# A change to a kernel

A Trainium2 kernel in Tile. Each change is traced through the code before it is run; then its result is given, and at the end why.

## The inputs

From the reference program:

~~~python
D_MODEL = 1024
BATCH = 1
SEQ = 1024
DEPTH = 1
ATTN_HEADS = 8
ATTN_KV_HEADS = 2
ATTN_HEAD_DIM = 64
ATTN_GROUP = ATTN_HEADS // ATTN_KV_HEADS
WINDOW = 128
ATTN_BLOCK = WINDOW
ATTN_Q_WIDTH = ATTN_HEADS * ATTN_HEAD_DIM
ATTN_KV_WIDTH = ATTN_KV_HEADS * ATTN_HEAD_DIM
MLSTM_HEADS = 4
MLSTM_QK_DIM = 64
MLSTM_V_DIM = 128
MLSTM_QK_WIDTH = MLSTM_HEADS * MLSTM_QK_DIM
MLSTM_V_WIDTH = MLSTM_HEADS * MLSTM_V_DIM
MLSTM_CHUNK = 128
CONV_WIDTH = 4
D_FF = -(-(8 * D_MODEL) // (3 * 256)) * 256
NORM_EPS = 1e-6
SPLIT_SIZES = (ATTN_Q_WIDTH, ATTN_KV_WIDTH, ATTN_KV_WIDTH,
               2 * MLSTM_QK_WIDTH, MLSTM_V_WIDTH,
               MLSTM_V_WIDTH, MLSTM_HEADS, MLSTM_HEADS,
               D_MODEL, D_MODEL)
IN_WIDTH = sum(SPLIT_SIZES)
kernel_name = "hybrid_swa_sink_alibi_mlstm_gated_swiglu"
_drawn_inputs = setup_inputs
def setup_inputs(seed: int = 0) -> dict:
    key = jax.random.key(seed)
    ks = jax.random.split(key, 20)
    f32 = jnp.float32
    def nrm(k, shape, scale):
        return jax.random.normal(k, shape, f32) * scale
    return {
        "x": nrm(ks[0], (BATCH, SEQ, D_MODEL), 1.0),
        "norm1_g": 1.0 + nrm(ks[1], (DEPTH, D_MODEL), 0.02),
        "w_in": nrm(ks[2], (DEPTH, D_MODEL, IN_WIDTH), D_MODEL ** -0.5),
        "conv_w": nrm(ks[3], (DEPTH, CONV_WIDTH, 2 * MLSTM_QK_WIDTH), CONV_WIDTH ** -0.5),
        "conv_b": nrm(ks[4], (DEPTH, 2 * MLSTM_QK_WIDTH), 0.01),
        "i_bias": nrm(ks[5], (DEPTH, MLSTM_HEADS), 0.1),
        "f_bias": jnp.linspace(3.0, 6.0, MLSTM_HEADS, dtype=f32)[None, :] + nrm(ks[6], (DEPTH, MLSTM_HEADS), 0.1),
        "mlstm_norm_g": 1.0 + nrm(ks[7], (DEPTH, MLSTM_V_WIDTH), 0.02),
        "attn_sinks": nrm(ks[8], (DEPTH, ATTN_HEADS), 0.5),
        "w_attn_branch": nrm(ks[9], (DEPTH, ATTN_Q_WIDTH, D_MODEL), ATTN_Q_WIDTH ** -0.5),
        "w_mlstm_branch": nrm(ks[10], (DEPTH, MLSTM_V_WIDTH, D_MODEL), MLSTM_V_WIDTH ** -0.5),
        "w_out": nrm(ks[11], (DEPTH, D_MODEL, D_MODEL), D_MODEL ** -0.5),
        "norm2_g": 1.0 + nrm(ks[12], (DEPTH, D_MODEL), 0.02),
        "w_ffn_gate": nrm(ks[13], (DEPTH, D_MODEL, D_FF), D_MODEL ** -0.5),
        "w_ffn_up": nrm(ks[14], (DEPTH, D_MODEL, D_FF), D_MODEL ** -0.5),
        "w_ffn_down": nrm(ks[15], (DEPTH, D_FF, D_MODEL), D_FF ** -0.5),
        "final_norm_g": 1.0 + nrm(ks[16], (D_MODEL,), 0.02),
    }
def setup_inputs(seed=0):
    import zlib
    import numpy as np
    out = dict(_drawn_inputs(seed))
    spreads = {}
    factors = {'norm1_g': 3.939,
     'conv_b': 30.729,
     'i_bias': 64.0,
     'mlstm_norm_g': 8.0,
     'attn_sinks': 32.361,
     'norm2_g': 4.062,
     'final_norm_g': 8.167}
    for name, (base, spread) in spreads.items():
        noise = np.random.default_rng([zlib.crc32(name.encode()), seed]).standard_normal(out[name].shape)
        drawn = base * np.exp(spread * noise) if base else spread * noise
        out[name] = __import__('jax').numpy.asarray(drawn.astype(out[name].dtype))
    for name, factor in factors.items():
        out[name] = (out[name] * factor).astype(out[name].dtype)
    return out
~~~

## The kernel

This version passes the check below.

~~~python
from contextlib import ExitStack
import numpy as np
import concourse.bass as bass
import concourse.tile as tile
from concourse import mybir
from concourse._compat import with_exitstack
F32 = mybir.dt.float32
F32R = mybir.dt.float32r
AF = mybir.ActivationFunctionType
ALU = mybir.AluOpType
PSUM = bass.MemoryType.PSUM
P = 128
S = 1024
D = 1024
FF = 2816
KD = D // P
NF = FF // P
NT = S // P
HALF = 512
EPS = 1e-6
BIG = 3.0e38
BF16 = mybir.dt.bfloat16
C_G1, C_G2, C_G3, C_GM, C_CW, C_CB, C_SINK, C_IB, C_FB, C_END = 0, 8, 16, 24, 28, 44, 48, 56, 57, 58
@with_exitstack
def hybrid_block(ctx, tc, xT, xt, par, g3row, cst, cmask, abias, w_fm, w_mv, w_br, w_o, w_gu, w_dn, out):
    nc = tc.nc
    V, A, G, T = nc.vector, nc.scalar, nc.gpsimd, nc.tensor
    NB, NB2, NX = 37, 5, 1032
    cp = ctx.enter_context(tc.tile_pool(name="cp", bufs=1))
    sb = ctx.enter_context(tc.tile_pool(name="sb", bufs=1))
    wp = ctx.enter_context(tc.tile_pool(name="wp", bufs=1))
    wk = ctx.enter_context(tc.tile_pool(name="wk", bufs=3))
    sm = ctx.enter_context(tc.tile_pool(name="sm", bufs=2))
    pm = ctx.enter_context(tc.tile_pool(name="pm", bufs=3, space=PSUM))
    ph_a = ExitStack()
    pa = ph_a.enter_context(tc.tile_pool(name="pa", bufs=2, space=PSUM))
    ph_0 = ExitStack()
    p0 = ph_0.enter_context(tc.tile_pool(name="p0", bufs=6))
    def blk(name, dtype=F32, n=1024):
        return sb.tile([P, n], dtype, name=name, tag="blk", bufs=NB)
    def work(name, dtype=F32):
        return wk.tile([P, HALF], dtype, name=name, tag="wk", bufs=3)
    def mm_ps():
        return pm.tile([P, HALF], F32, name="mm", tag="mm", bufs=3)
    def sc_ps():
        return pa.tile([P, HALF], F32, name="sc", tag="sc", bufs=2)
    def tp_ps():
        return pa.tile([P, HALF], F32, name="tp", tag="tp", bufs=2)
    def po_ps():
        return pa.tile([P, HALF], F32, name="po", tag="po", bufs=1)
    lo_eng = [V]
    def split(hi, lo, src, eng=V):
        A.activation(hi, src, AF.Copy)
        eng.tensor_tensor(lo, src, hi.bitcast(F32), ALU.subtract)
    def weights(src, nk, w=P):
        return weights_split(weights_load(src, nk * w), nk, w)
    def weights_load(src, n, first=None):
        raw = wp.tile([P, n], F32, name="wraw", tag="wraw", bufs=2)
        if first is None:
            nc.sync.dma_start(out=raw, in_=src)
        else:
            for h in range(2):
                first(h)
                nc.sync.dma_start(out=raw[:, hs(h)], in_=src[:, hs(h)])
        return raw
    def weights_split(raw, nk, w=P):
        n = nk * w
        per = 512 // w if w <= P else 2
        parts = []
        for c in range(0, n, per * w):
            hi = wp.tile([P, per * w], F32R, name="whi", tag="whi", bufs=5)
            lo = wp.tile([P, per * w], F32R, name="wlo", tag="wlo", bufs=5)
            split(hi, lo, raw[:, c:c + per * w], lo_eng[0])
            parts.append((hi, lo))
        def at(k):
            hi, lo = parts[k // per]
            o = (k % per) * w
            return hi[:, o:o + w], lo[:, o:o + w]
        return at
    def product(ps, terms):
        n = len(terms)
        for i, (ah, al, bh, bl) in enumerate(terms):
            T.matmul(ps, ah, bh, start=(i == 0), stop=False)
            T.matmul(ps, ah, bl, start=False, stop=False)
            T.matmul(ps, al, bh, start=False, stop=(i == n - 1))
    def hs(h):
        return slice(h * HALF, (h + 1) * HALF)
    def proj(wt, act, nk, h, ps=None):
        ps = mm_ps() if ps is None else ps
        product(ps, [wt(k) + act(k, h) for k in range(nk)])
        return ps
    def pv2(b):
        return b.rearrange("p (h t) -> p h t", h=2)
    prm = cp.tile([P, C_END], F32, name="prm")
    nc.sync.dma_start(out=prm, in_=par)
    ones = cp.tile([P, P], F32, name="ones")
    V.memset(ones, 1.0)
    nhalf = cp.tile([P, 8], F32, name="nhalf")
    V.memset(nhalf, -0.5)
    idn = cp.tile([P, P], F32, name="idn")
    mbr = cp.tile([P, HALF + P], F32R, name="mbr")
    nsink = cp.tile([P, 8], F32, name="nsink")
    Rt = cp.tile([P, S], F32, name="Rt")
    rstd1 = cp.tile([P, NT], F32, name="rstd1")
    def rstd_of(dst, ss, n, nt):
        V.tensor_scalar(dst[:, :nt], ss, 1.0 / n, EPS, ALU.mult, ALU.add)
        G.tensor_tensor(dst[:, :nt], dst[:, :nt], nhalf[:, :nt], ALU.pow)
    def rows_of(dst, rs, c0, ps):
        for t in range(4):
            T.matmul(ps[:, t * P:(t + 1) * P], rs[:, c0 + t:c0 + t + 1].to_broadcast([P, P]), idn, start=True, stop=True)
        A.activation(dst, ps, AF.Copy)
    ones_r = cp.tile([P, P], F32R, name="ones_r")
    A.activation(ones_r, ones, AF.Copy)
    warm = po_ps()
    for _ in range(22):
        T.matmul(warm[:, 0:P], ones_r, ones_r, start=True, stop=True)
    u = []
    wq = [None] * 4
    wr = []
    def load_x(k):
        xr = p0.tile([P, S], F32, name="xr", tag="x", bufs=6)
        if k == 0:
            wr.append(weights_load(w_fm[0], 1024, lambda h: nc.sync.dma_start(out=xr[:, hs(h)], in_=xT[0][:, hs(h)])))
        else:
            nc.sync.dma_start(out=xr, in_=xT[k])
        if k == 1:
            wr.append(weights_load(w_fm[1], 1024))
        return xr
    xrs = [load_x(k) for k in range(4)]
    for k in range(KD):
        xr = xrs[k]
        h_, l_ = blk("uh", F32R), blk("ul", F32R)
        g = prm[:, C_G1 + k:C_G1 + k + 1]
        for c in (hs(0), hs(1)) if k == 0 else (slice(0, S),):
            A.activation(h_[:, c], xr[:, c], AF.Copy, scale=g)
            V.scalar_tensor_tensor(l_[:, c], xr[:, c], g, h_[:, c].bitcast(F32), ALU.mult, ALU.subtract)
            if k == 0 and c == hs(0):
                wq[0] = weights_split(wr[0], KD)
        u.append((h_, l_))
        if k + 4 < KD:
            xrs.append(load_x(k + 4))
        if k == 1:
            wq[k] = weights_split(wr[k], KD)
        if k in (2, 4):
            wq[k // 2 + 1] = weights(w_fm[k // 2 + 1], KD)
    nc.sync.dma_start(out=idn, in_=cst)
    ss1 = sm.tile([P, 8], F32, name="ss1", bufs=1)
    for t in range(NT):
        x_ = p0.tile([P, S], F32, name="xt", tag="x", bufs=6)
        nc.sync.dma_start(out=x_, in_=xt[t])
        if t % 2 == 0:
            A.activation(x_, x_, AF.Square, accum_out=ss1[:, t:t + 1])
        else:
            V.tensor_tensor_reduce(x_, x_, x_, 1.0, 0.0, ALU.mult, ALU.add, ss1[:, t:t + 1])
    rstd_of(rstd1, ss1, D, NT)
    u_ = lambda k, h: (u[k][0][:, hs(h)], u[k][1][:, hs(h)])
    for h in range(2):
        rows_of(Rt[:, hs(h)], rstd1, h * 4, po_ps())
    qT = [[None, None], [None, None]]
    banks = [mm_ps, mm_ps, mm_ps, sc_ps, sc_ps, tp_ps, tp_ps, mm_ps]
    qps = []
    for i in range(4):
        wt = wq[i] or weights(w_fm[i], KD)
        for h in range(2):
            if i == 3 and h == 1:
                continue
            qps.append(proj(wt, u_, KD, h, banks[2 * i + h]()))
    wq3 = wt
    for h in range(2):
        for p in range(2):
            qT[h][p] = blk("qT")
    for i in range(4):
        for h in range(2):
            ps = qps[2 * i + h] if 2 * i + h < 7 else proj(wq3, u_, KD, 1)
            V.scalar_tensor_tensor(pv2(qT[h][i // 2])[:, i % 2], ps, 0.125, Rt[:, hs(h)], ALU.mult, ALU.mult)
    V.tensor_scalar(nsink, prm[:, C_SINK:C_SINK + 8], -1.0, None, ALU.mult)
    wt = weights(w_fm[4], KD)
    khl = [[blk("kh", F32R), blk("kl", F32R)] for g in range(2)]
    for h in range(2):
        ps = proj(wt, u_, KD, h)
        kf = work("kf")
        V.tensor_tensor(kf, ps, Rt[:, hs(h)], ALU.mult)
        for g in range(2):
            rows, rest = slice(g * 64, g * 64 + 64), slice(64 - g * 64, 128 - g * 64)
            kh, kl = khl[g][0][:, hs(h)], khl[g][1][:, hs(h)]
            A.activation(kh[rows], kf[rows], AF.Copy)
            A.activation(kh[rest], kf[rows], AF.Copy)
            V.tensor_tensor(kl[rows], kf[rows], kh[rows].bitcast(F32), ALU.subtract)
            V.tensor_copy(kl[rest], kl[rows].bitcast(F32))
    wt = weights(w_fm[5], KD)
    vT = blk("vT")
    vhl = []
    for h in range(2):
        ps = proj(wt, u_, KD, h)
        A.activation(vT[:, hs(h)], ps, AF.Copy)
        pt = tp_ps()
        vf = work("vf")
        for t in range(4):
            i = h * 4 + t
            T.transpose(pt[:, t * P:(t + 1) * P], vT[:, i * P:(i + 1) * P], idn)
        for t in range(4):
            i = h * 4 + t
            A.activation(vf[:, t * P:(t + 1) * P], pt[:, t * P:(t + 1) * P], AF.Copy, scale=rstd1[:, i:i + 1])
        v_ = blk("vhl", F32R).rearrange("p (a b d) -> p a b d", a=8, b=2)
        vf = vf.rearrange("p (a d) -> p a d", a=8)
        split(v_[:, :, 0], v_[:, :, 1], vf)
        vhl.append(v_)
    ab = sb.tile([P, 2048], BF16, name="ab", tag="blk", bufs=NB)
    nc.sync.dma_start(out=ab, in_=abias)
    abv = ab.rearrange("p (g h k) -> p g h k", g=2, h=4)
    ph_0.close()
    ph_a1 = ExitStack()
    pA = ph_a1.enter_context(tc.tile_pool(name="pA", bufs=2))
    o = [[None, None], [None, None]]
    st_a = {}
    def attn_a(n, g):
        half, pos = n // 4, (n % 4) * P
        c0 = P if n == 0 else 0
        rows = slice(g * 64, g * 64 + 64)
        rest = slice(64 - g * 64, 128 - g * 64)
        sv = pA.tile([P, 4, 256], F32, name="s", bufs=2)
        mx = sm.tile([P, 4], F32, name="mx")
        qs = pA.tile([P, 4, P], F32R, name="qs", bufs=2)
        for p in range(2):
            src, d = pv2(qT[half][p])[rows, :, pos:pos + P], slice(2 * p, 2 * p + 2)
            A.activation(qs[rows, d], src, AF.Copy)
            G.tensor_tensor(qs[rest, d], src, qs[rows, d].bitcast(F32), ALU.subtract)
        for p in range(2):
            ps = sc_ps()
            pv = ps.rearrange("p (h k) -> p h k", h=2)
            for i in range(2):
                for e in range(2):
                    T.matmul(pv[:, i, c0:256], qs[:, 2 * p + i], khl[g][e][:, (n - 1) * P + c0:(n + 1) * P],
                             start=(e == 0), stop=(e == 1))
            for i in range(2):
                hh = 2 * p + i
                V.tensor_tensor_reduce(sv[:, hh, c0:256], pv[:, i, c0:256], abv[:, g, hh, c0:256], 1.0, -BIG,
                                       ALU.add, ALU.max, mx[:, hh:hh + 1])
        sk = slice(g * 4, g * 4 + 4)
        nm = sm.tile([P, 4], F32, name="nm")
        V.scalar_tensor_tensor(nm, mx, -1.0, nsink[:, sk], ALU.mult, ALU.min)
        es = sm.tile([P, 4], F32, name="es")
        V.tensor_tensor(es, nm, nsink[:, sk], ALU.subtract)
        den = sm.tile([P, 4], F32, name="den")
        for hh in range(4):
            A.activation(sv[:, hh, c0:256], sv[:, hh, c0:256], AF.Exp, bias=nm[:, hh:hh + 1], scale=1.0,
                         accum_out=den[:, hh:hh + 1])
        A.activation(es, es, AF.Exp)
        V.tensor_tensor(den, den, es, ALU.add)
        V.reciprocal(den, den)
        for hh in range(4):
            G.tensor_scalar(sv[:, hh, c0:256], sv[:, hh, c0:256], den[:, hh:hh + 1], 1.0, ALU.mult, ALU.mult)
        st_a[n, g] = sv
    def attn_b(n, g):
        half, pos = n // 4, (n % 4) * P
        k0 = 1 if n == 0 else 0
        rows = slice(g * 64, g * 64 + 64)
        sv = st_a.pop((n, g))
        if g == 0 and n % 4 == 0:
            for p in range(2):
                o[half][p] = blk("o")
        pts = {}
        for kb in range(k0, 2):
            ps = tp_ps()
            for hh in range(4):
                T.transpose(ps[:, hh * P:(hh + 1) * P], sv[:, hh, kb * P:(kb + 1) * P], idn)
            hi = pA.tile([P, HALF], F32R, name="pth", bufs=3)
            lo = pA.tile([P, HALF], F32R, name="ptl", bufs=3)
            split(hi, lo, ps)
            pts[kb] = (hi, lo)
        st_a[n, g] = pts
    def attn_c(n, g):
        half, pos = n // 4, (n % 4) * P
        k0 = 1 if n == 0 else 0
        rows = slice(g * 64, g * 64 + 64)
        pts = st_a.pop((n, g))
        po = po_ps()
        for kb in range(k0, 2):
            i = n - 1 + kb
            for e in range(2):
                T.matmul(po, vhl[i // 4][:, (i % 4) * 2 + g], pts[kb][e], start=(kb == k0 and e == 0), stop=(kb == 1 and e == 1))
        ot = pA.tile([64, HALF], F32, name="ot", bufs=1)
        A.activation(ot, po[64:128], AF.Copy)
        for p in range(2):
            V.tensor_tensor(pv2(o[half][p])[rows, :, pos:pos + P], pv2(po[0:64, p * 256:(p + 1) * 256]),
                            pv2(ot[:, p * 256:(p + 1) * 256]), ALU.add)
    qk = [[None, None], [None, None]]
    def conv_items():
        for i in range(4):
            wt = weights(w_fm[6 + i], KD)
            cr = blk("cr")
            for h in range(2):
                ps = proj(wt, u_, KD, h)
                V.tensor_tensor(cr[:, hs(h)], ps, Rt[:, hs(h)], ALU.mult)
                if i % 2 == 0:
                    qk[i // 2][h] = blk("qk")
                res = pv2(qk[i // 2][h])[:, i % 2]
                acc = work("acc")
                cw = lambda j: prm[:, C_CW + i * 4 + j:C_CW + i * 4 + j + 1]
                V.tensor_scalar(acc, cr[:, hs(h)], cw(3), None, ALU.mult)
                for j in range(2, -1, -1):
                    lag = 3 - j
                    z0 = lag if h == 0 else 0
                    dst = acc if j else res
                    if j == 0 and z0:
                        V.tensor_copy(res[:, 0:z0], acc[:, 0:z0])
                    V.scalar_tensor_tensor(dst[:, z0:], cr[:, h * HALF + z0 - lag:(h + 1) * HALF - lag], cw(j),
                                           acc[:, z0:], ALU.mult, ALU.add)
                yield
    gt = cp.tile([P, 64], F32, name="gt")
    vbv = []
    def mv_items():
        for grp in range(2):
            ws_ = [weights(w_mv[grp, i], 4, 260) for i in range(2)]
            for t in range(NT):
                if grp == 0 and t % 2 == 0:
                    vbv.append(blk("vb", F32, NX).rearrange("p (c h v) -> p c h v", c=2, h=4))
                ps = mm_ps()
                ts = slice(t * P, (t + 1) * P)
                for k in range(KD):
                    wh, wl = ws_[k // 4](k % 4)
                    T.matmul(ps[:, 0:260], u[k][0][:, ts], wh, start=(k == 0), stop=False)
                    T.matmul(ps[:, 0:260], u[k][0][:, ts], wl, start=False, stop=False)
                    T.matmul(ps[:, 0:260], u[k][1][:, ts], wh, start=False, stop=(k == KD - 1))
                vd = vbv[t // 2][:, t % 2, grp * 2:grp * 2 + 2]
                A.activation(vd[:, :, 0:128], pv2(ps[:, 0:256]), AF.Copy, scale=rstd1[:, t:t + 1])
                V.tensor_scalar(vd[:, :, 128], ps[:, 0:2], 1.0, 1.0, ALU.max, ALU.min)
                V.tensor_scalar(gt[:, grp * 32 + t * 4:grp * 32 + t * 4 + 4], ps[:, 256:260], rstd1[:, t:t + 1], None, ALU.mult)
                yield
    def silu_qk():
        for i in range(4):
            for h in range(2):
                r = pv2(qk[i // 2][h])[:, i % 2]
                A.activation(r, r, AF.Silu, bias=prm[:, C_CB + i:C_CB + i + 1])
    def run(it, n=1):
        for _ in range(n):
            next(it, None)
    def gate(dst, wt, h, sigmoid=True):
        ps = proj(wt, u_, KD, h)
        V.tensor_tensor(dst, ps, Rt[:, hs(h)], ALU.mult)
        if sigmoid:
            A.activation(dst, dst, AF.Sigmoid)
    mg = []
    def ga_items():
        for j in range(KD):
            wt = weights(w_fm[10 + j], KD)
            mg.append(blk("mg"))
            for h in range(2):
                gate(mg[j][:, hs(h)], wt, h, False)
                yield
    conv, mvi, gai = conv_items(), mv_items(), ga_items()
    units = [(n, g) for n in range(NT) for g in range(2)]
    lo_eng[0] = G
    attn_a(*units[0])
    run(conv)
    for i in range(16):
        if i + 1 < 16:
            attn_a(*units[i + 1])
        run(conv) if i < 7 else run(mvi, 2)
        attn_b(*units[i])
        if i > 0:
            attn_c(*units[i - 1])
        if i == 8:
            silu_qk()
    run(mvi, 16)
    run(gai)
    attn_c(*units[15])
    run(gai)
    ph_a1.close()
    pA = ph_a.enter_context(tc.tile_pool(name="pA2", bufs=2))
    r32 = slice(0, 32)
    mb = wp.tile([P, HALF], F32, name="mb", tag="wraw", bufs=2)
    nc.sync.dma_start(out=mb, in_=cmask)
    V.tensor_copy(mbr[:, 0:HALF], mb)
    V.tensor_copy(mbr[:, HALF:HALF + P], idn)
    nmu = cp.tile([32, P], F32, name="nmu")
    gtok = cp.tile([P, 160], F32, name="gtok")
    def gates():
        gv = pA.tile([P, NX], F32, name="gv", tag="X", bufs=2)[:, 0:1024].rearrange("p (a t) -> p a t", a=8)
        gw = pA.tile([P, NX], F32, name="gw", tag="Y", bufs=2)[:, 0:1024].rearrange("p (a t) -> p a t", a=8)
        pg = sc_ps()
        for a in range(2):
            T.transpose(pg[r32, a * P:(a + 1) * P], gt[:, a * 32:(a + 1) * 32], idn)
        ip, f_, na, lf, b_, cz = (gv[r32, a, :] for a in range(6))
        z, wi, enm, wst, mu = (gw[r32, a, :] for a in range(5))
        V.tensor_scalar(ip, pg[r32, 0:P], prm[r32, C_IB:C_IB + 1], None, ALU.add)
        V.tensor_scalar(f_, pg[r32, P:2 * P], prm[r32, C_FB:C_FB + 1], None, ALU.add)
        V.scalar_tensor_tensor(na, f_, -1.0, f_, ALU.mult, ALU.min)
        A.activation(na, na, AF.Exp)
        A.activation(na, na, AF.Ln, bias=1.0)
        V.scalar_tensor_tensor(lf, f_, 0.0, na, ALU.min, ALU.subtract)
        V.tensor_tensor_scan(b_, ones[r32, :], lf, 0.0, ALU.mult, ALU.add)
        V.tensor_tensor(z, ip, b_, ALU.subtract)
        V.tensor_tensor_scan(cz, z, z, -BIG, ALU.max, ALU.max)
        yield
        pc = po_ps()
        T.matmul(pc[0:1, 0:32], b_[:, P - 1:P], idn[r32, r32], start=True, stop=True)
        T.matmul(pc[0:1, 32:64], cz[:, P - 1:P], idn[r32, r32], start=True, stop=True)
        row = sm.tile([1, 64], F32, name="row", bufs=1)
        V.tensor_copy(row, pc[0:1, 0:64])
        mpr = sm.tile([1, 36], F32, name="mpr", bufs=1)
        V.memset(mpr[:, 0:4], 0.0)
        rv = row.rearrange("p (a c h) -> p a c h", a=2, h=4)
        mv_ = mpr.rearrange("p (c h) -> p c h", h=4)
        for h in range(4):
            V.tensor_tensor_scan(mv_[:, 1:9, h], rv[:, 1, :, h], rv[:, 0, :, h], 0.0, ALU.max, ALU.add)
        yield
        pc2 = po_ps()
        T.matmul(pc2[r32, 0:1], mpr[0:1, 0:32], ones[0:1, 0:1], start=True, stop=True)
        mp = sm.tile([32, 1], F32, name="mp", bufs=1)
        V.tensor_copy(mp, pc2[r32, 0:1])
        V.tensor_scalar(mu, cz, mp, None, ALU.max)
        V.tensor_scalar(nmu, mu, -1.0, None, ALU.mult)
        A.activation(wi, mu, AF.Exp, bias=mp, scale=-1.0)
        V.tensor_tensor(na, b_, mu, ALU.add)
        A.activation(enm, na, AF.Exp, scale=-1.0)
        A.activation(wst, z, AF.Exp, bias=nmu[:, P - 1:P], scale=1.0)
        V.tensor_scalar(wst, wst, 0.125, None, ALU.mult)
        dg = sm.tile([32, 32], F32, name="dg", bufs=1)
        V.tensor_scalar(dg, idn[r32, r32], wi[:, P - 1:P], None, ALU.mult)
        yield
        pt = sc_ps()
        for a in range(4):
            T.transpose(pt[:, a * 32:(a + 1) * 32], gw[r32, a, :], idn[r32, r32])
        T.matmul(pt[:, 128:160], ones[r32, :], dg, start=True, stop=True)
        V.tensor_copy(gtok, pt[:, 0:160])
        yield
    tz, twi, tenm, tws, tdec = (gtok[:, a * 32:(a + 1) * 32] for a in range(5))
    hT = [None] * 4
    st_m, C = {}, [None]
    def hd(c, w, h):
        return pv2(qk[w][c // 4])[(h % 2) * 64:(h % 2) * 64 + 64, h // 2, (c % 4) * P:(c % 4 + 1) * P]
    def col(c, t_, h):
        return t_[:, c * 4 + h:c * 4 + h + 1]
    def slot(h):
        i = (h % 2) * 2 + h // 2
        return slice(i * P, (i + 1) * P)
    def ml_a(c):
        pw = sc_ps()
        T.matmul(pw, mbr[:, HALF:HALF + P], mbr[:, 0:HALF], start=True, stop=False)
        for h in range(4):
            j = c * 4 + h
            T.matmul(pw[:, slot(h)], idn[r32, j:j + 1].to_broadcast([32, P]), nmu, start=False, stop=(h == 3))
        x_ = pA.tile([P, NX], F32, name="wsw", tag="X", bufs=2)
        w_, sw = x_[:, 0:HALF], x_[:, HALF:1024]
        for h in range(4):
            A.activation(w_[:, slot(h)], pw[:, slot(h)], AF.Exp, bias=col(c, tz, h), scale=1.0)
        for e in range(2):
            psc = sc_ps()
            for i in range(2):
                h = 2 * i + e
                T.matmul(psc[:, i * P:(i + 1) * P], hd(c, 1, h), hd(c, 0, h), start=True, stop=True)
            es_ = slice(e * 256, e * 256 + 256)
            V.scalar_tensor_tensor(sw[:, es_], psc[:, 0:256], 0.125, w_[:, es_], ALU.mult, ALU.mult)
        kw = None
        if c < NT - 1:
            pk = sc_ps()
            for p in range(2):
                T.transpose(pk[:, p * P:(p + 1) * P], pv2(qk[1][c // 4])[:, p, (c % 4) * P:(c % 4 + 1) * P], idn)
            kw = pA.tile([P, 256], F32, name="kw", bufs=2)
            V.tensor_tensor(kw.rearrange("p (h d) -> p h d", h=4), pk[:, 0:256].rearrange("p (h d) -> p h d", h=4),
                            tws[:, c * 4:c * 4 + 4].unsqueeze(2).to_broadcast([P, 4, 64]), ALU.mult)
        st_m[c] = (sw, kw)
    def ml_b(c):
        sw, kw = st_m.pop(c)
        vc = vbv[c // 2][:, c % 2]
        y_ = pA.tile([P, NX], F32, name="num", tag="Y", bufs=2)
        num = y_[:, 0:516].rearrange("p (h v) -> p h v", h=4)
        hn = y_[:, 516:1028]
        Cc = C[0]
        if c > 0:
            for e in range(2):
                pq = tp_ps()
                pqv = pv2(pq[:, 0:258])
                for i in range(2):
                    T.matmul(pqv[:, i], hd(c, 0, 2 * i + e), Cc[e * 64:e * 64 + 64, i], start=True, stop=True)
                for i in range(2):
                    A.activation(num[:, 2 * i + e], pqv[:, i], AF.Copy, scale=col(c, twi, 2 * i + e))
        if c < NT - 1:
            Cn = pA.tile([P, 2, 129], F32, name="C", bufs=2)
            for p in range(2):
                pcc = po_ps()
                pcv = pv2(pcc[:, 0:258])
                for i in range(2):
                    T.matmul(pcv[:, i], kw[:, p * P:(p + 1) * P], vc[:, 2 * p + i], start=True, stop=True)
                for i in range(2):
                    r = slice(i * 64, i * 64 + 64)
                    if Cc is None:
                        V.tensor_copy(Cn[r, p], pcv[r, i])
                    else:
                        V.scalar_tensor_tensor(Cn[r, p], Cc[r, p], col(c, tdec, 2 * p + i)[r], pcv[r, i], ALU.mult, ALU.add)
            C[0] = Cn
        for p in range(2):
            pn = tp_ps()
            pnv = pv2(pn[:, 0:258])
            for i in range(2):
                T.matmul(pnv[:, i], sw[:, slot(2 * p + i)], vc[:, 2 * p + i], start=True, stop=True)
            if c == 0:
                V.tensor_copy(num[:, 2 * p:2 * p + 2], pnv)
            else:
                V.tensor_tensor(num[:, 2 * p:2 * p + 2], pnv, num[:, 2 * p:2 * p + 2], ALU.add)
        den = sm.tile([P, 4], F32, name="mden")
        V.scalar_tensor_tensor(den, num[:, :, 128], -1.0, num[:, :, 128], ALU.mult, ALU.max)
        V.tensor_tensor(den, den, tenm[:, c * 4:c * 4 + 4], ALU.max)
        V.reciprocal(den, den)
        ssq = sm.tile([P, 4], F32, name="mss")
        for h in range(4):
            A.activation(hn[:, h * P:(h + 1) * P], num[:, h, 0:128], AF.Square, scale=den[:, h:h + 1],
                         accum_out=ssq[:, h:h + 1])
        rstd_of(ssq, ssq, 128, 4)
        V.tensor_tensor(den, den, ssq, ALU.mult)
        for h in range(4):
            V.tensor_scalar(hn[:, h * P:(h + 1) * P], num[:, h, 0:128], den[:, h:h + 1], None, ALU.mult)
        st_m[c, 1] = hn
    def ml_c(c):
        hn = st_m.pop((c, 1))
        if c % 2 == 0:
            hT[c // 2] = blk("hT")
        ph = po_ps()
        for h in range(4):
            T.transpose(ph[:, h * P:(h + 1) * P], hn[:, h * P:(h + 1) * P], idn)
        A.activation(hT[c // 2].rearrange("p (h t) -> p h t", h=4)[:, :, (c % 2) * P:(c % 2 + 1) * P],
                     ph.rearrange("p (h t) -> p h t", h=4), AF.Copy)
    for _ in gates():
        run(gai)
    ml_a(0)
    run(gai)
    for c in range(NT):
        if c + 1 < NT:
            ml_a(c + 1)
        ml_b(c)
        run(gai)
        if c > 0:
            ml_c(c - 1)
    ml_c(NT - 1)
    run(gai, 16)
    ph_a.close()
    lo_eng[0] = V
    pB = ctx.enter_context(tc.tile_pool(name="pB", bufs=1))
    pb = ctx.enter_context(tc.tile_pool(name="pb", bufs=1, space=PSUM))
    def blk2(name, dtype=F32):
        return pB.tile([P, NX], dtype, name=name, tag="blk2", bufs=NB2)[:, 0:1024]
    n_mm = [0]
    def mm_ps():
        n_mm[0] += 1
        if n_mm[0] % 2:
            return pm.tile([P, HALF], F32, name="mm", tag="mm", bufs=3)
        return pb.tile([P, HALF], F32, name="mb", tag="mb", bufs=3)
    def st_ps():
        return pb.tile([P, HALF], F32, name="st", tag="st", bufs=2)
    os_ = [[None, None], [None, None]]
    for h in range(2):
        for p in range(2):
            hi, lo = blk("oh", F32R), blk2("ol", F32R)
            split(hi, lo, o[h][p])
            os_[h][p] = (pv2(hi), pv2(lo))
    o_ = lambda k, h: tuple(b[:, k % 2] for b in os_[h][k // 2])
    for j in range(KD):
        wt = weights(w_br[j], 4)
        A.activation(mg[j], mg[j], AF.Sigmoid)
        for h in range(2):
            ps = proj(wt, o_, 4, h)
            V.tensor_tensor(mg[j][:, hs(h)], ps, mg[j][:, hs(h)], ALU.mult)
    hs_ = [[None, None], [None, None]]
    for i in range(4):
        wt = weights(w_fm[18 + i], KD)
        for h in range(2):
            if i % 2 == 0:
                hs_[h][i // 2] = (pv2(blk2("hh", F32R)), pv2(blk("hl", F32R)))
            sg = work("sg")
            gate(sg, wt, h)
            for q in range(2):
                V.scalar_tensor_tensor(sg[:, q * 256:(q + 1) * 256],
                                       hT[h * 2 + q][:, i * 256:(i + 1) * 256], prm[:, C_GM + i:C_GM + i + 1],
                                       sg[:, q * 256:(q + 1) * 256], ALU.mult, ALU.mult)
            hi, lo = (b[:, i % 2] for b in hs_[h][i // 2])
            split(hi, lo, sg)
    h_ = lambda k, h: tuple(b[:, k % 2] for b in hs_[h][k // 2])
    m = []
    for j in range(KD):
        wt = weights(w_fm[22 + j], KD)
        wy = weights(w_br[8 + j], 4)
        sgs = []
        for h in range(2):
            sg = work("sg")
            gate(sg, wt, h)
            sgs.append(sg)
        for h in range(2):
            sg = sgs[h]
            ps = proj(wy, h_, 4, h)
            V.tensor_tensor(sg, ps, sg, ALU.mult)
            V.tensor_tensor(mg[j][:, hs(h)], sg, mg[j][:, hs(h)], ALU.add)
        hi, lo = blk("mh", F32R), blk("ml", F32R)
        split(hi, lo, mg[j])
        m.append((hi, lo))
    m_ = lambda k, h: (m[k][0][:, hs(h)], m[k][1][:, hs(h)])
    x2 = [[blk2("x2") if 2 * tp + d < NB2 else blk("x2") for d in range(2)] for tp in range(4)]
    f = []
    ss2 = cp.tile([P, 2, 8], F32, name="ss2")
    def x2v(t, d):
        return pv2(x2[t // 2][d])[:, t % 2]
    def square_sum(t, d, dst, on_act):
        junk = work("junk")
        if on_act:
            A.activation(junk, x2v(t, d), AF.Square, accum_out=dst)
        else:
            V.tensor_tensor_reduce(junk, x2v(t, d), x2v(t, d), 1.0, 0.0, ALU.mult, ALU.add, dst)
    def to_tokens(xc, j, h):
        pt = st_ps()
        for t in range(4):
            T.transpose(pt[:, t * P:(t + 1) * P], xc[:, h * HALF + t * P:h * HALF + (t + 1) * P], idn)
        for q in range(2):
            dst = pv2(x2[h * 2 + q][j // 4])[:, :, (j % 4) * P:(j % 4 + 1) * P]
            src = pv2(pt[:, q * 256:(q + 1) * 256])
            if q == 0:
                A.activation(dst, src, AF.Copy)
            else:
                V.tensor_copy(dst, src)
        if j % 4 == 3:
            for t in range(h * 4, h * 4 + 4):
                square_sum(t, j // 4, ss2[:, j // 4, t:t + 1], j == 3 or t % 2 == 0)
    later = []
    for j in range(KD):
        wt = weights(w_o[j], KD)
        xr = wp.tile([P, 1024], F32, name="xr2", tag="wraw", bufs=2)
        nc.sync.dma_start(out=xr, in_=xT[j])
        xc = blk("xc")
        hi, lo = blk("fh", F32R), blk("fl", F32R)
        g = prm[:, C_G2 + j:C_G2 + j + 1]
        for h in range(2):
            ps = proj(wt, m_, KD, h)
            V.tensor_tensor(xc[:, hs(h)], ps, xr[:, hs(h)], ALU.add)
            A.activation(hi[:, hs(h)], xc[:, hs(h)], AF.Copy, scale=g)
            V.scalar_tensor_tensor(lo[:, hs(h)], xc[:, hs(h)], g, hi[:, hs(h)].bitcast(F32), ALU.mult, ALU.subtract)
            later.append((xc, j, h))
            if len(later) > 1:
                to_tokens(*later.pop(0))
        f.append((hi, lo))
    to_tokens(*later.pop(0))
    rstd2 = sm.tile([P, 8], F32, name="rstd2", bufs=1)
    V.tensor_tensor(rstd2, ss2[:, 0], ss2[:, 1], ALU.add)
    rstd_of(rstd2, rstd2, D, NT)
    f_ = lambda k, h: (f[k][0][:, hs(h)], f[k][1][:, hs(h)])
    GRP = 2
    NG = NF // GRP
    g3 = blk("g3")
    nc.sync.dma_start(out=g3, in_=g3row)
    def gate_up(gi):
        res = []
        for i in range(GRP):
            wg = weights(w_gu[(gi * GRP + i) * 2], KD)
            sgs = []
            pss = [proj(wg, f_, KD, h) for h in range(2)]
            if gi == 0 and i == 0:
                wd.append(down_w(0))
                for h in range(2):
                    rows_of(Rt[:, hs(h)], rstd2, h * 4, st_ps())
            for h in range(2):
                ps = pss[h]
                sg = work("sg")
                V.tensor_tensor(sg, ps, Rt[:, hs(h)], ALU.mult)
                A.activation(sg, sg, AF.Silu)
                V.tensor_tensor(sg, sg, Rt[:, hs(h)], ALU.mult)
                sgs.append(sg)
            wu = weights(w_gu[(gi * GRP + i) * 2 + 1], KD)
            hi, lo = blk("gh", F32R), blk("gl", F32R)
            for h in range(2):
                ps = proj(wu, f_, KD, h)
                V.tensor_tensor(sgs[h], ps, sgs[h], ALU.mult)
                split(hi[:, hs(h)], lo[:, hs(h)], sgs[h])
            res.append((hi, lo))
        return res
    def down_w(gi):
        wd = []
        for i in range(GRP):
            raw = wp.tile([P, 1024], F32, name="wraw", tag="wraw", bufs=2)
            nc.sync.dma_start(out=raw, in_=w_dn[gi * GRP + i])
            hi, lo = blk("dh", F32R), blk("dl", F32R)
            split(hi, lo, raw)
            wd.append((hi, lo))
        return wd
    def down(wd, res, last):
        for t in range(NT):
            ts = slice(t * P, (t + 1) * P)
            for d in range(2):
                ps = mm_ps()
                product(ps, [(res[i][0][:, ts], res[i][1][:, ts], wd[i][0][:, hs(d)], wd[i][1][:, hs(d)]) for i in range(GRP)])
                V.tensor_tensor(x2v(t, d), ps, x2v(t, d), ALU.add)
                if last:
                    if d == 0:
                        ss = sm.tile([P, 4], F32, name="ss3")
                    square_sum(t, d, ss[:, d:d + 1], True)
            if last:
                V.tensor_tensor(ss[:, 2:3], ss[:, 0:1], ss[:, 1:2], ALU.add)
                rstd_of(ss[:, 2:3], ss[:, 2:3], D, 1)
                for d in range(2):
                    V.scalar_tensor_tensor(x2v(t, d), x2v(t, d), ss[:, 2:3], g3[:, hs(d)], ALU.mult, ALU.mult)
                    nc.sync.dma_start(out=out[0, ts, hs(d)], in_=x2v(t, d))
    wd = []
    prev = gate_up(0)
    for gi in range(NG):
        if gi > 0:
            wd.append(down_w(gi))
        nxt = gate_up(gi + 1) if gi + 1 < NG else None
        down(wd.pop(), prev, gi == NG - 1)
        prev = nxt
def _layout(i):
    f = np.float32
    a = {k: np.asarray(v) for k, v in i.items()}
    x = a["x"][0]
    xT = np.ascontiguousarray(x.T).reshape(KD, P, S)
    par = np.zeros((P, C_END), f)
    par[:, C_G1:C_G1 + 8] = a["norm1_g"][0].reshape(8, P).T
    par[:, C_G2:C_G2 + 8] = a["norm2_g"][0].reshape(8, P).T
    par[:, C_G3:C_G3 + 8] = a["final_norm_g"].reshape(8, P).T
    par[:, C_GM:C_GM + 4] = a["mlstm_norm_g"][0].reshape(4, P).T
    par[:, C_CW:C_CW + 16] = a["conv_w"][0].reshape(4, 4, P).transpose(2, 1, 0).reshape(P, 16)
    par[:, C_CB:C_CB + 4] = a["conv_b"][0].reshape(4, P).T
    par[:, C_SINK:C_SINK + 8] = a["attn_sinks"][0][None, :]
    par[0:32, C_IB] = np.tile(a["i_bias"][0], 8)
    par[0:32, C_FB] = np.tile(a["f_bias"][0], 8)
    cst = np.eye(P, dtype=f)
    si, ti = np.arange(P)[:, None], np.arange(P)[None, :]
    cmask = np.tile(np.where(si <= ti, 0.0, -1.0e30).astype(f), (1, 4))
    dist = (np.arange(P)[:, None] - np.arange(2 * P)[None, :] + P)
    valid = (dist >= 0) & (dist < P)
    slopes = np.exp2(-8.0 * np.arange(1, 9, dtype=f) / 8).astype(f)
    ab = np.stack([np.where(valid, -(sl * dist.astype(f)), -BIG).astype(f) for sl in slopes])
    import ml_dtypes
    abias = np.ascontiguousarray(ab.transpose(1, 0, 2)).reshape(P, 2048).astype(ml_dtypes.bfloat16)
    def cols(w):
        K, N = w.shape
        return np.ascontiguousarray(w.reshape(K // P, P, N // P, P).transpose(2, 1, 0, 3)).reshape(N // P, P, K)
    w = a["w_in"][0]
    aq = w[:, 0:512].reshape(D, 2, 4, 64).transpose(0, 2, 1, 3).reshape(D, 512)
    w_fm = cols(np.concatenate([aq, w[:, 512:1280], w[:, 2312:3336], w[:, 1792:2304], w[:, 3336:4360]], axis=1))
    mv = w[:, 1280:1792]
    g0 = np.concatenate([mv[:, 0:256], w[:, 2304:2308]], axis=1)
    g1 = np.concatenate([mv[:, 256:512], w[:, 2308:2312]], axis=1)
    w_mv = np.stack([g.reshape(2, 4, P, 260).transpose(0, 2, 1, 3).reshape(2, P, 1040) for g in (g0, g1)])
    wa = a["w_attn_branch"][0].reshape(2, 4, 64, D).transpose(1, 0, 2, 3).reshape(512, D)
    w_br = np.concatenate([cols(wa), cols(a["w_mlstm_branch"][0])], axis=0)
    w_o = cols(a["w_out"][0])
    w_gu = np.stack([cols(a["w_ffn_gate"][0]), cols(a["w_ffn_up"][0])], axis=1).reshape(2 * NF, P, D)
    w_dn = a["w_ffn_down"][0].reshape(NF, P, D)
    return [xT, x.reshape(NT, P, D), par, np.tile(a["final_norm_g"][None, :], (P, 1)), cst, cmask, abias, w_fm, w_mv, w_br, w_o, w_gu, w_dn]
_NAMES = ["xT", "xt", "par", "g3row", "cst", "cmask", "abias", "w_fm", "w_mv", "w_br", "w_o", "w_gu", "w_dn"]
def kernel(**inputs):
    import concourse.bacc as _bacc
    from concourse.bass_utils import run_bass_kernel_spmd as _run
    nc = _bacc.Bacc("TRN2", target_bir_lowering=False, num_devices=1, dynamic_dma_scratch_size=1024)
    arrays, args = {}, []
    for name, arr in zip(_NAMES, _layout(inputs)):
        arr = np.ascontiguousarray(arr)
        arrays[f"in_{name}_dram"] = arr
        args.append(nc.dram_tensor(f"in_{name}_dram", arr.shape, mybir.dt.from_np(arr.dtype), kind="ExternalInput").ap())
    args.append(nc.dram_tensor("out_0_dram", (1, S, D), F32, kind="ExternalOutput").ap())
    with tile.TileContext(nc) as tc:
        hybrid_block(tc, *args)
    r = _run(nc, [arrays], core_ids=[0])
    return r.results[0]["out_0_dram"]
~~~

## The check

Each version is built for the chip and then run in the instruction-level simulator with its race detector on. The run must end, and the outputs must be finite and agree with the reference within bounds. A version can fail by a data race, a semaphore race, a deadlock, NaN or inf, wrong values, a read of memory that it has not written, or a refusal by the build. The simulator fills memory that was never written with NaN and refuses most reads of bytes that still belong to an earlier tile. Tile gives a tile its slot at its first write; tiles of one tag take their slots in the order in which the code first writes them, while other ready work may be reordered; a deadlock over slots is found when the kernel is built.

## Change 1, to the kernel above

~~~diff
--- before.py
+++ after.py
@@ -20,9 +20,9 @@
 EPS = 1e-6
 BIG = 3.0e38
 BF16 = mybir.dt.bfloat16
-C_G1, C_G2, C_G3, C_GM, C_CW, C_CB, C_SINK, C_IB, C_FB, C_END = 0, 8, 16, 24, 28, 44, 48, 56, 57, 58
+C_G1, C_G2, C_G3, C_GM, C_CW, C_CB, C_SINK, C_IB, C_FB, C_SEL, C_HM, C_END = 0, 8, 16, 24, 28, 44, 48, 56, 57, 58, 66, 70
 @with_exitstack
-def hybrid_block(ctx, tc, xT, xt, par, g3row, cst, cmask, abias, w_fm, w_mv, w_br, w_o, w_gu, w_dn, out):
+def hybrid_block(ctx, tc, xT, xt, par, g3row, cst, abias, w_fm, w_mv, w_br, w_o, w_gu, w_dn, out):
     nc = tc.nc
     V, A, G, T = nc.vector, nc.scalar, nc.gpsimd, nc.tensor
     NB, NB2, NX = 37, 5, 1032
@@ -98,7 +98,7 @@
     nhalf = cp.tile([P, 8], F32, name="nhalf")
     V.memset(nhalf, -0.5)
     idn = cp.tile([P, P], F32, name="idn")
-    mbr = cp.tile([P, HALF + P], F32R, name="mbr")
+    selr = cp.tile([64, 8], F32R, name="selr")
     nsink = cp.tile([P, 8], F32, name="nsink")
     Rt = cp.tile([P, S], F32, name="Rt")
     rstd1 = cp.tile([P, NT], F32, name="rstd1")
@@ -369,10 +369,8 @@
     ph_a1.close()
     pA = ph_a.enter_context(tc.tile_pool(name="pA2", bufs=2))
     r32 = slice(0, 32)
-    mb = wp.tile([P, HALF], F32, name="mb", tag="wraw", bufs=2)
-    nc.sync.dma_start(out=mb, in_=cmask)
-    V.tensor_copy(mbr[:, 0:HALF], mb)
-    V.tensor_copy(mbr[:, HALF:HALF + P], idn)
+    V.tensor_copy(selr, prm[0:64, C_SEL:C_SEL + 8])
+    nmub = cp.tile([64, HALF], F32R, name="nmub")
     nmu = cp.tile([32, P], F32, name="nmu")
     gtok = cp.tile([P, 160], F32, name="gtok")
     def gates():
@@ -416,6 +414,12 @@
         A.activation(enm, na, AF.Exp, scale=-1.0)
         A.activation(wst, z, AF.Exp, bias=nmu[:, P - 1:P], scale=1.0)
         V.tensor_scalar(wst, wst, 0.125, None, ALU.mult)
+        spread = work("spread")[r32].rearrange("p (h t) -> p h t", h=4)
+        V.tensor_tensor(spread, nmu.unsqueeze(1).to_broadcast([32, 4, P]),
+                        prm[r32, C_HM:C_HM + 4].unsqueeze(2).to_broadcast([32, 4, P]), ALU.mult)
+        nv = nmub.rearrange("p (h t) -> p h t", h=4)
+        A.activation(nv[0:32], spread, AF.Copy)
+        V.tensor_tensor(nv[32:64], spread, nv[0:32].bitcast(F32), ALU.subtract)
         dg = sm.tile([32, 32], F32, name="dg", bufs=1)
         V.tensor_scalar(dg, idn[r32, r32], wi[:, P - 1:P], None, ALU.mult)
         yield
@@ -437,14 +441,13 @@
         return slice(i * P, (i + 1) * P)
     def ml_a(c):
         pw = sc_ps()
-        T.matmul(pw, mbr[:, HALF:HALF + P], mbr[:, 0:HALF], start=True, stop=False)
-        for h in range(4):
-            j = c * 4 + h
-            T.matmul(pw[:, slot(h)], idn[r32, j:j + 1].to_broadcast([32, P]), nmu, start=False, stop=(h == 3))
+        T.matmul(pw, selr[:, c:c + 1].to_broadcast([64, P]), nmub, start=True, stop=True)
         x_ = pA.tile([P, NX], F32, name="wsw", tag="X", bufs=2)
         w_, sw = x_[:, 0:HALF], x_[:, HALF:1024]
         for h in range(4):
             A.activation(w_[:, slot(h)], pw[:, slot(h)], AF.Exp, bias=col(c, tz, h), scale=1.0)
+        wv = w_.rearrange("p (h t) -> p h t", h=4)
+        G.affine_select(wv, wv, [[0, 4], [1, P]], ALU.is_ge, 0.0, base=0, channel_multiplier=-1)
         for e in range(2):
             psc = sc_ps()
             for i in range(2):
@@ -719,9 +722,10 @@
     par[:, C_SINK:C_SINK + 8] = a["attn_sinks"][0][None, :]
     par[0:32, C_IB] = np.tile(a["i_bias"][0], 8)
     par[0:32, C_FB] = np.tile(a["f_bias"][0], 8)
+    r = np.arange(64) % 32
+    par[0:64, C_SEL:C_SEL + 8] = r[:, None] // 4 == np.arange(8)[None, :]
+    par[0:64, C_HM:C_HM + 4] = r[:, None] % 4 == np.array([0, 2, 1, 3])[None, :]
     cst = np.eye(P, dtype=f)
-    si, ti = np.arange(P)[:, None], np.arange(P)[None, :]
-    cmask = np.tile(np.where(si <= ti, 0.0, -1.0e30).astype(f), (1, 4))
     dist = (np.arange(P)[:, None] - np.arange(2 * P)[None, :] + P)
     valid = (dist >= 0) & (dist < P)
     slopes = np.exp2(-8.0 * np.arange(1, 9, dtype=f) / 8).astype(f)
@@ -743,8 +747,8 @@
     w_o = cols(a["w_out"][0])
     w_gu = np.stack([cols(a["w_ffn_gate"][0]), cols(a["w_ffn_up"][0])], axis=1).reshape(2 * NF, P, D)
     w_dn = a["w_ffn_down"][0].reshape(NF, P, D)
-    return [xT, x.reshape(NT, P, D), par, np.tile(a["final_norm_g"][None, :], (P, 1)), cst, cmask, abias, w_fm, w_mv, w_br, w_o, w_gu, w_dn]
-_NAMES = ["xT", "xt", "par", "g3row", "cst", "cmask", "abias", "w_fm", "w_mv", "w_br", "w_o", "w_gu", "w_dn"]
+    return [xT, x.reshape(NT, P, D), par, np.tile(a["final_norm_g"][None, :], (P, 1)), cst, abias, w_fm, w_mv, w_br, w_o, w_gu, w_dn]
+_NAMES = ["xT", "xt", "par", "g3row", "cst", "abias", "w_fm", "w_mv", "w_br", "w_o", "w_gu", "w_dn"]
 def kernel(**inputs):
     import concourse.bacc as _bacc
     from concourse.bass_utils import run_bass_kernel_spmd as _run
~~~

### Trace

1. The hunks.
- Constants: `C_SEL`=58, `C_HM`=66, `C_END`=70; `prm` widens to [128,70]; argument `cmask` goes.
- `mbr` [128,640] F32R is replaced by `selr` [64,8] F32R in `cp`.
- The `mb` load (tag `wraw`) and two copies go; `selr` is copied from `prm`; `nmub` [64,512] F32R is added in `cp`.
- In `gates`: `spread` (tag `wk`), then hi and lo written to `nmub` partitions 0:32 and 32:64.
- In `ml_a`: five matmuls into `pw` (tag `sc`) become one; the mask moves after the Exp as `G.affine_select` on `w_` (tag `X`).
- `_layout`: fills the selector columns, drops `cmask` from the list and `_NAMES`.

2. Arguments. The signature, the returned list and `_NAMES` each lose `cmask` at the same position: `cst, abias, w_fm`. Twelve arrays, twelve names, plus `out`. Aligned.

3. Space and slots. Per partition `cp` loses 640×4 = 2560 bytes and gains 32 (`selr`), 2048 (`nmub`) and 48 (`prm`): 2128, so it shrinks. Removing `mb` frees one use of `wraw`; the waits that go with it guarded only `mbr`, which has no reader left. `spread` takes one of three `wk` slots. Other `wk` users at that time? `ga_items` calls `gate(mg[j][:, hs(h)], wt, h, False)` with `mg` as destination, no `work` tile. The last earlier ones are `acc` tiles, read within their own step. `spread` is released after the subtract, so no slot cycle forms.

4. Selector values. `par[0:64, C_SEL+c]` is 1 where `(r%32)//4 == c`. `C_HM+i` is 1 where `r%4 == [0,2,1,3][i]`. `slot(h)` gives i = (h%2)*2 + h//2: h=0→0, h=1→2, h=2→1, h=3→3. So slot 1 holds head 2 and slot 2 head 1, matching `[0,2,1,3]`. For c=3, slot 1: rows 12..15 and 44..47 are selected, only r=14 and 46 are non-zero in that slot, and 14 = 3*4+2. For c=0, slot 0: rows 0 and 32. For c=7, slot 3: rows 31 and 63. The sum hi+lo restores `nmu[c*4+h, t]`, which is what the old `idn[r32, j:j+1]` matmul selected.

5. Writers before readers. `prm` is loaded whole from `par`. `selr` is written by `V.tensor_copy` on all 64 partitions. `nmu` is written by `V.tensor_scalar(nmu, mu, -1.0, ...)` above the new lines. `nmub` gets 0:32 from `A.activation` and 32:64 from the subtract, 512 columns each, before `ml_a(0)`, which follows the finished `gates()` loop. Every byte the matmul reads has a writer.

6. Operand legality. The first `tensor_tensor` reads `nmu` and `prm[r32]`, both from partition 0. The subtract reads `spread` and `nv[0:32]`, both starting at partition 0; only the output starts at 32, a quadrant start. The Trainium skill, "VectorE: DVE Perf Modes", restricts differing starts of the SBUF inputs, and these are equal. The matmul has K=64 on both operands from partition 0, both F32R, output [128,512] fp32, one bank, `start=True, stop=True`, so written-bits are cleared and all columns overwritten. `affine_select` works on `w_`, an SBUF tile, which GpSimd may touch. Its signature is not printed; the arguments read as t − p ≥ 0 kept, else 0.0, equal to the old `si <= ti`. Tile orders it after the four Exp writes and before `V.scalar_tensor_tensor(sw[:, es_], ..., w_[:, es_], ...)` through the shared tile.

7. What does the Exp now see above the diagonal? Partition s, column t of `pw` holds −mu[t], with `bias=col(c, tz, h)` = z[s]. mu[t] = max(cz[t], mp), and cz is the running max of z up to t. For s ≤ t the argument is ≤ 0. For s > t the old first matmul added −1e30 and Exp gave 0. Now the argument is z[s] − mu[t], unbounded above. fp32 Exp overflows beyond about 88.7. Can it reach that?

8. Size of z = ip − b_. The normed input is scaled by `norm1_g` ≈ 3.939 and `w_in` has variance 1/1024, so each gate pre-activation has standard deviation about 3.94. `i_bias`×64 has deviation 6.4 but is constant per head and cancels in z[s] − z[t]. f = f_bias + N(0, 3.94), lf = −softplus(−f). For head 0, f_bias ≈ 3: E[max(−f,0)] = 3.94·φ(0.761) − 3·Φ(−0.761) = 3.94·0.2986 − 3·0.2233 = 0.507. The log1p(e^−|f|) term integrates to π²/6 = 1.645 times a density near zero of about 0.076: 0.125. Mean 0.63 per step, so −b grows by about 80 over 127 steps. Per-step variance: E[max(−f,0)²] = (9+15.5)·0.2233 − 3·3.94·0.2986 = 1.94, about 2.05 with the smooth part, minus 0.40, about 1.65. Over 127 steps the deviation is √(127·1.65) ≈ 14.5.

9. The largest argument per chunk, head 0. Chunk 0: `V.memset(mpr[:, 0:4], 0.0)` gives mp=0, so mu[0] = max(z[0], 0), typically a few units. The max over late s of z[s] adds the best ip among the last positions, about +4 above the drift. Argument ≈ 80 + 4 − 2 ≈ 82 ± 15; over 88.7 with probability about one third. Chunks 1..7: mp = max(cz_last, m) + b_last, roughly the i-bias plus 4, so the ip terms cancel and the argument is about 79 ± 14.5; probability about a quarter each. No overflow in all eight: 0.67 × 0.75^7 ≈ 0.09. Head 1, f_bias ≈ 4: mean about 0.32+0.10 = 0.42, drift 53 ± 12, a small extra chance. The ±0.1 draw on f_bias moves the head 0 drift by about ±3. So an inf in `w_` after `A.activation(w_[:, slot(h)], ..., AF.Exp, ...)` is about 90% likely.

10. Does the inf travel? It sits only at s > t. `affine_select` replaces those elements with 0.0 rather than multiplying, so `sw` is formed from finite values and the output would match the reference. No `accum_out` on this Exp carries it elsewhere. The inf does exist in SBUF, written by ScalarE and read by GpSimd as input. Whether the simulator stops on a non-finite intermediate is not printed, and the Trainium skill does not say; the check lists NaN or inf as a failure.

11. Other Exps are untouched: `wi`, `wst` have arguments ≤ 0, and `enm` is as before. Precision of hi+lo with a 0/1 selector is near fp32 for values of order 100.

12. Weighing. No race, slot cycle, unwritten read or illegal operand was found; the riskiest new access, the matmul's read of `nmub` 32:64, is closed by the subtract in step 5. The one fault is data-driven and independent of schedule: unmasked Exp arguments above 88.7 in head 0, likely in at least one chunk. It is masked before the output, so a pass remains possible if intermediates go unchecked or no chunk overflows. The forecast is failure by inf on the way, at the Exp result in `ml_a`.

Verdict before the run: it produces NaN or inf (chance of passing: 33 in 100).

### Result

The version produced NaN or inf.

~~~text
NonfiniteError: dt.float32@sc_3043_set:[[512, 128], [1, 128]]_acted has 4 nonfinite elements, 0.0244140625%
~~~

## Trying a fix

Steps 7 to 9 found it: the 128 by 128 slice with row step 512 is `pw[:, slot(h)]`, tag `sc`, and 4 of its 16384 `Exp` results overflow. A repair must bound the sum `z[s] - mu[t]` before `Exp`, since `affine_select` comes later.

~~~diff
--- before.py
+++ after.py
@@ -446,5 +446,6 @@
         w_, sw = x_[:, 0:HALF], x_[:, HALF:1024]
         for h in range(4):
-            A.activation(w_[:, slot(h)], pw[:, slot(h)], AF.Exp, bias=col(c, tz, h), scale=1.0)
+            V.tensor_scalar(w_[:, slot(h)], pw[:, slot(h)], col(c, tz, h), 0.0, ALU.add, ALU.min)
+        A.activation(w_, w_, AF.Exp)
         wv = w_.rearrange("p (h t) -> p h t", h=4)
         G.affine_select(wv, wv, [[0, 4], [1, P]], ALU.is_ge, 0.0, base=0, channel_multiplier=-1)
~~~

The sum is capped at 0, so every `Exp` result is at most 1. For s <= t the sum was already at most 0 up to rounding, so kept values do not change in substance. No tile or slot is added; the PSUM input and pointer scalar follow forms already used. What remains is a second fault that the stop hid: the mask direction of `affine_select` or the precision of the hi and lo rows. Both look sound. Chance of passing: 90 in 100.

The patched version passed the check.

The pass confirms that bounding the sum suffices and that the outputs agree with the `affine_select` mask kept; the patched version was not run on a chip. The patch cures the fault: no inf arises. It adds four VectorE instructions, and one `Exp` over `w_`, which waits for all four slots, takes the place of the four by head. A −1.0e30 term added before `Exp` would also mend it, at the cost of the mask's move.

## Why change 1 failed

The deciding rule comes from the message: a nonfinite activation result stops the run at once, before `G.affine_select` can replace it. Before the change, the matmul of `mbr` put −1.0e30 into `pw` wherever s > t, so Exp gave 0 there.

By the code, the overflow lies only where `affine_select` writes 0.0, and the Exp has no `accum_out`, so likely only the checker objects; the version was not run on a chip.

The trace in hindsight. Steps 7 to 9 decide the case and hold. Step 6 rested on a reading of `affine_select` whose signature is not printed. The failing run left it untested; the patched version keeps the call and its outputs agree with the reference, which bears the reading out. Step 10 left open whether the simulator stops on a nonfinite intermediate; the message settles that it does, even for a few elements. The runs also show that the build accepted the new operands and found no slot cycle, as steps 3 and 6 held.

To carry over. When a change moves a mask from before an Exp to after it, size the unmasked argument against 88.7 with the real input scales, since a running-max stabiliser bounds only the kept side. The simulator stops on an inf in the activation result even where a later select would overwrite it.
